# A change to a kernel

A Trainium2 kernel in Tile. Each change is traced through the code before it is run; then its result is given, and at the end why.

## The inputs

From the reference program:

~~~python
D_MODEL = 1024
BATCH = 1
SEQ = 2048
DEPTH = 1
D_MIX = D_MODEL
DN_WIDTH = D_MIX // 2
DN_HEADS = 4
DN_HEAD_DIM = DN_WIDTH // DN_HEADS
CONV_K = 4
DN_CHUNK = 64
SGU_WIDTH = D_MIX - DN_WIDTH
SGU_GROUPS = 4
SGU_GROUP_DIM = SGU_WIDTH // SGU_GROUPS
SGU_CHUNK = 128
IN_COLS = 4 * DN_WIDTH + 2 * DN_HEADS + 2 * SGU_WIDTH
MOE_GROUPS = 8
EXPERTS_PER_GROUP = 8
N_EXPERTS = MOE_GROUPS * EXPERTS_PER_GROUP
TOP_K = 2
D_EXPERT = D_MODEL // 2
MOE_BLOCK = 128
DEEPNORM_ALPHA = (2.0 * DEPTH) ** 0.25
DEEPNORM_BETA = (8.0 * DEPTH) ** -0.25
LN_EPS = 1e-5
RMS_EPS = 1e-6
kernel_name = "hybrid_deltanet_sgu_hmoe_deepnorm"
_first_inputs = setup_inputs
_narrow_inputs = setup_inputs
~~~

The reference program's inputs, by name, type and shape:

~~~text
x: float32 [1, 2048, 1024]
w_in: float32 [1, 1024, 3080]
conv_w: float32 [1, 4, 1536]
a_log: float32 [1, 4]
dt_bias: float32 [1, 4]
dn_norm_w: float32 [1, 128]
sgu_ln_g: float32 [1, 512]
sgu_ln_b: float32 [1, 512]
w_spatial: float32 [1, 4, 128, 128]
b_spatial: float32 [1, 4, 128]
w_out: float32 [1, 1024, 1024]
ln1_g: float32 [1, 1024]
ln1_b: float32 [1, 1024]
w_router_group: float32 [1, 1024, 8]
b_router_group: float32 [1, 8]
w_router_expert: float32 [1, 1024, 64]
b_router_expert: float32 [1, 64]
w_gate: float32 [1, 64, 1024, 512]
w_up: float32 [1, 64, 1024, 512]
w_down: float32 [1, 64, 512, 1024]
ln2_g: float32 [1, 1024]
ln2_b: float32 [1, 1024]
~~~

## The kernel

This version passes the check below. Parts that the changes do not touch are left out, as marked.

~~~python
import math
from contextlib import ExitStack
import numpy as np
import concourse.bass as bass
import concourse.tile as tile
from concourse import mybir
from concourse.masks import make_identity
F32 = mybir.dt.float32
FR = mybir.dt.float32r
BF = mybir.dt.bfloat16
I32 = mybir.dt.int32
U32 = mybir.dt.uint32
AF = mybir.ActivationFunctionType
OP = mybir.AluOpType
AX = mybir.AxisListType
PSUM = bass.MemoryType.PSUM
P = 128
D = 1024
S = 2048
NT = S // P
CH = 512
NCH = S // CH
TPC = CH // P
H = 4
KD = D // P
NE = 64
DE = 512
# ... lines 28 to 31 left out
SENT = 4096
def bc(ap, shape):
    return ap.to_broadcast(shape)
# ... lines 35 to 37 left out
class Threads:
    def __init__(self):
        self.t = 0.0
        self.side = []
    def add(self, gen, prio, delay=0):
        s = [prio, self.t + delay, gen, True]
        self.side.append(s)
        self.side.sort(key=lambda x: x[0])
        return s
    def step(self, s):
        r = next(s[2], None)
        if r is None:
            s[3] = False
            self.side.remove(s)
# ... lines 52 to 55 left out
    def ready(self):
        for s in self.side:
# ... lines 58 to 60 left out
    def main(self, gen):
        for pe in gen:
# ... lines 63 to 65 left out
            while s is not None and n < 2:
# ... lines 67 to 69 left out
    def finish(self, *streams):
        if streams and not any(s[3] for s in streams):
            return
        while any(s[3] for s in (streams or self.side)):
            s = self.ready()
            if s is None:
                s = min(self.side, key=lambda x: x[1])
            self.step(s)
class K:
    def __init__(self, tc, ins, out, scr):
        self.tc, self.nc, self.i, self.out, self.scr = tc, tc.nc, ins, out, scr
    def split(self, hi, lo, src):
        nc = self.nc
        nc.scalar.activation(hi, src, AF.Copy)
        nc.vector.tensor_tensor(lo, src, hi.bitcast(F32), OP.subtract)
    def mm3(self, out, xh, xl, wh, wl, start, stop):
        nc = self.nc
        nc.tensor.matmul(out, xh, wh, start=start, stop=False)
        nc.tensor.matmul(out, xh, wl, start=False, stop=False)
        nc.tensor.matmul(out, xl, wh, start=False, stop=stop)
# ... lines 90 to 97 left out
    def mixer(self, base, keep, moe_load):
        tc, nc, I = self.tc, self.nc, self.i
# ... lines 100 to 105 left out
        WP = 1040
        right = ExitStack()
        left = ExitStack()
        def pool(ctx, name, bufs, side, space=None):
            kw = {"space": space} if space is not None else {}
            return ctx.enter_context(tc.tile_pool(name=name, bufs=bufs, side=side, reuse_waits="tile", **kw))
        fp = pool(right, "m_f", 4, "right")
        tp = pool(right, "m_t", 2, "right")
        sp = pool(right, "m_s", 2, "right")
# ... lines 115 to 117 left out
        cp = pool(left, "m_c", 1, "left")
        xp = pool(left, "m_x", 4, "left")
        wp = pool(left, "m_w", 2, "left")
        bp = pool(left, "m_b", 2, "left")
        ones = cp.tile([P, P], F32, name="ones")
        nc.vector.memset(ones, 1.0)
        tri = cp.tile([P, P], F32, name="tri")
        nc.gpsimd.affine_select(tri, ones, pattern=[[1, P]], compare_op=OP.is_ge, fill=0.0,
                                base=0, channel_multiplier=-1)
        gts = cp.tile([P, P], F32, name="gts")
        nc.gpsimd.affine_select(gts, ones, pattern=[[-1, P]], compare_op=OP.is_gt, fill=0.0,
                                base=0, channel_multiplier=1)
        convw = cp.tile([P, 12, 4], F32, name="convw")
        nc.sync.dma_start(convw, I["conv_w"])
        alog = cp.tile([P, H], F32, name="alog")
        nc.sync.dma_start(alog, I["a_log"].partition_broadcast(P))
        dtb = cp.tile([P, H], F32, name="dtb")
        nc.sync.dma_start(dtb, I["dt_b"].partition_broadcast(P))
        sgg = cp.tile([P, H], F32, name="sgg")
        nc.sync.dma_start(sgg, I["sgu_g"])
        sgb = cp.tile([P, H], F32, name="sgb")
        nc.sync.dma_start(sgb, I["sgu_b"])
        dnw = cp.tile([P, 1], F32, name="dnw")
        nc.sync.dma_start(dnw, I["dn_w"])
        wsT = cp.tile(hb, F32, name="wsT")
        nc.sync.dma_start(wsT, I["w_sp"])
        cst = cp.tile(hb, F32, name="cst")
        nc.sync.dma_start(cst.rearrange("p g t -> p (g t)"), I["b_sp"].partition_broadcast(P))
        zero = cp.tile([P, 512], F32, name="zero")
        fill = cp.tile([P, 512], I32, name="fill")
        blk = {P: ones}
        bm = {}
        id16 = cp.tile([P, CB, CB], F32, name="id16")
        hpos = cp.tile([P, 16], F32, name="hpos")
        carry = cp.tile([P, 12, 3], F32, name="carry")
        St = [sp.tile(hb, F32, name=f"S{z}", bufs=1) for z in range(2)]
        def setup():
            nc.gpsimd.affine_select(wsT, wsT, pattern=[[0, H], [1, P]], compare_op=OP.is_ge, fill=0.0,
                                    base=0, channel_multiplier=-1)
            nc.gpsimd.memset(zero, 0.0)
            nc.gpsimd.memset(fill, SENT)
# ... lines 159 to 161 left out
            for b in (16, 32, 64):
                t = cp.tile([P, P], F32, name=f"blk{b}")
                tv = t.rearrange("p (a c) -> p a c", c=b)
                nc.gpsimd.affine_select(tv, ones.rearrange("p (a c) -> p a c", c=b),
                                        pattern=[[-b, P // b], [0, b]], compare_op=OP.is_ge,
                                        fill=0.0, base=0, channel_multiplier=1)
                nc.gpsimd.affine_select(tv, tv, pattern=[[b, P // b], [0, b]], compare_op=OP.is_ge,
                                        fill=0.0, base=b - 1, channel_multiplier=-1)
                blk[b] = t
            for b in (16, 32, 64):
                t = cp.tile([P, P], F32, name=f"bm{b}")
                nc.vector.tensor_tensor(t, blk[2 * b], blk[b], OP.subtract)
                nc.vector.tensor_tensor(t, t, gts, OP.mult)
                bm[b] = t
            nc.gpsimd.affine_select(id16, bc(ones[:, 0:1].unsqueeze(2), [P, CB, CB]), pattern=[[1, CB], [-1, CB]],
                                    compare_op=OP.is_equal, fill=0.0, base=0, channel_multiplier=0)
            nc.scalar.activation(alog, alog, AF.Exp)
            pr = psd.tile([P, 512], F32, tag="dn", name="prs")
            nc.tensor.matmul(pr, ones, wsT.rearrange("p g t -> p (g t)"), start=True, stop=True)
            for g in range(H):
                nc.vector.scalar_tensor_tensor(cst[:, g, :], pr[:, g * P:(g + 1) * P], sgb[:, g:g + 1], cst[:, g, :],
# ... lines 183 to 192 stand in the diff
        def prefill():
            if prefills:
                dst, src = prefills.pop()
                nc.sync.dma_start(dst.rearrange("p (a b) -> p a b", b=512), src)
        def mask(m):
            return bc(m.unsqueeze(1), hb)
        def rows(v):
            return bc(v.unsqueeze(2), hb)
        class Feed:
            def __init__(f, wp, pieces, parts, depth=2, ahead=1):
                f.parts = parts
                f.wp, f.src, f.raw, f.out, f.depth, f.ahead = wp, list(pieces), [], [], depth, ahead
                f.next_load = f.next_split = f.next_get = 0
            def load(f):
                while f.next_load < len(f.src) and f.next_load < f.next_split + f.depth:
                    ap, n, width, dst = f.src[f.next_load]
                    r = f.wp.tile([P, WP], F32, tag="raw", bufs=f.depth, name="wr")
                    rv = r[:, :n * width].rearrange("p (k n) -> p k n", k=n)
                    nc.sync.dma_start(rv, ap)
                    f.raw.append(rv)
                    f.next_load += 1
            def split(f):
                ap, n, width, dst = f.src[f.next_split]
                if dst is None:
                    hi = f.wp.tile([P, WP], FR, tag="hi", bufs=f.parts, name="whi")[:, :n * width].rearrange("p (k n) -> p k n", k=n)
                    lo = f.wp.tile([P, WP], FR, tag="lo", bufs=f.parts, name="wlo")[:, :n * width].rearrange("p (k n) -> p k n", k=n)
                else:
                    hi, lo = dst()
                f.load()
                self.split(hi, lo, f.raw.pop(0))
                f.out.append((hi, lo))
                f.next_split += 1
                f.load()
            def get(f):
                f.next_get += 1
                while f.next_split < min(len(f.src), f.next_get + f.ahead):
                    f.split()
                return f.out.pop(0)
        def four(lhsT, rhs, name):
            p = psd.tile(hb, F32, tag="dn", name=name)
# ... lines 233 to 235 left out
        def tfour(src, name):
            p = psd.tile(hb, F32, tag="dn", name=name)
            for h in range(H):
                nc.tensor.transpose(p[:, h, :], src(h), ident)
            return p
        def sumsq(pt, out4):
            sq = tp.tile(hb, F32, tag="ta", bufs=5, name="sq")
            nc.scalar.activation(sq, pt, AF.Square)
            nc.vector.tensor_reduce(out4, sq, AX.X, OP.add)
# ... lines 245 to 248 left out
        def xpiece(o, q):
            while len(o.xh) <= q:
                h, l = o.feed.get()
                o.xh.append(h), o.xl.append(l)
        def tokmajor(o, width, fin):
            ws = []
            for u in range(0, TPC, 2):
                ps = [psb.tile([P, 512], F32, tag="big", name="pz") for _ in range(2)]
                for k in range(KD):
                    xpiece(o, k // 2)
                    if len(ws) <= k // 4:
                        ws.append(o.feed.get())
                    hi, lo = ws[k // 4]
                    for z in range(2):
                        ts = slice((u + z) * P, (u + z + 1) * P)
                        self.mm3(ps[z][:, :width], xsl(o.xh, k, ts), xsl(o.xl, k, ts), hi[:, k % 4, :], lo[:, k % 4, :],
                                 k == 0, k == KD - 1)
# ... lines 266 to 268 left out
        def chmajor(o, fin):
            hi, lo = o.feed.get()
            ps = psb.tile([P, 512], F32, tag="big", name="pm")
            for k in range(KD):
                self.mm3(ps, hi[:, k, :], lo[:, k, :], xsl(o.xh, k, slice(0, CH)), xsl(o.xl, k, slice(0, CH)),
                         k == 0, k == KD - 1)
                yield 650
            fin(ps)
        def conv(o, m, out):
            def fin(ps):
                pj = bp.tile([P, CH + 3], F32, tag="pj", name="pj")
                nc.gpsimd.tensor_copy(pj[:, :3], carry[:, m, :])
                nc.scalar.activation(pj[:, 3:], ps, AF.Copy)
                nc.scalar.activation(out, ps, AF.Copy, scale=convw[:, m, 3:4])
# ... lines 283 to 288 left out
        def xtile():
            return (xp.tile([P, 2, CH], FR, tag="xh", name="xh"), xp.tile([P, 2, CH], FR, tag="xl", name="xl"))
        def start(c):
            o = O()
            o.c = c
            xq = [(I["xT"][c, :, 2 * q:2 * q + 2, :], 2, CH, xtile) for q in range(4)]
            wv = [(I["w_v"][0, :, k:k + n, :], n, 260, None) for k, n in GV]
            pcs = [xq[0], wv[0], xq[1], xq[2], wv[1], xq[3]]
            pcs += [(I["w_v"][1, :, k:k + n, :], n, 260, None) for k, n in GV]
            pcs += [(I["w_q"][16 + h], KD, P, None) for h in range(H)]
            pcs += [(I["w_q"][m], KD, P, None) for m in range(16)]
            o.xh, o.xl = [], []
            o.feed = Feed(wp, pcs, 3)
            o.feed.load()
            return o
        def main_a(o, side, done):
            o.ba = sp.tile([P, TPC, 8], F32, tag="ba", name="ba", bufs=1)
            o.uT = bp.tile([P, H, CH], F32, tag="G", name="uT", bufs=1)
            o.vg = [bp.tile([P, 512], F32, tag="kv", name="vg", bufs=5) for _ in range(TPC)]
# ... lines 308 to 316 left out
            gn = side(gate_norm(o), 3, 3000)
# ... lines 318 to 321 left out
            o.gt = side(gating(o), 1, 1000)
        def main_b(o, side, done):
            side(gates(o), 2)
            ks = []
            for h in range(H):
# ... lines 327 to 329 left out
                ks.append(bp.tile([P, CH], F32, tag="kv", name="kT", bufs=5))
                yield from conv(o, h, ks[h])
            kp = side(kprep(o, ks), 1, 6000)
# ... lines 333 to 384 left out
        def gates(o):
# ... lines 386 to 389 left out
            be = sp.tile(sh, F32, tag="be", name="be", bufs=1)
# ... lines 391 to 404 left out
            pg = psd.tile([P, 512], F32, tag="dn", name="pg")
# ... lines 406 to 417 left out
            for t in range(TPC):
                pd = psd.tile([P, 512], F32, tag="dn", name="pd")
# ... lines 420 to 422 left out
                nc.gpsimd.affine_select(d, d, pattern=[[0, H], [1, P]], compare_op=OP.is_ge, fill=0.0,
                                        base=0, channel_multiplier=-1)
                o.dec.append(d)
                yield 860, 0
        def blocks(d):
            return d.rearrange("w b r s -> (b r) w s")
        def kprep(o, ks):
# ... lines 430 to 434 left out
            for t in range(TPC):
                pt = tfour(lambda h: ks[h][:, t * P:(t + 1) * P], "ptk")
# ... lines 437 to 467 left out
        def merge(o):
# ... lines 469 to 514 left out
            for t in range(0, TPC, 2):
# ... lines 516 to 533 left out
                for z in range(2):
                    T = fp.tile(hb, F32, tag="T", name="T")
                    nc.gpsimd.tensor_tensor(T, XY[z][0], o.dec[t + z], OP.mult)
                    o.T[t + z] = T
        def vprep(o, vs):
            o.vb = []
            for t in range(TPC):
                pt = tfour(lambda h: vs[h][:, t * P:(t + 1) * P], "ptv")
# ... lines 542 to 545 left out
        def qprep(o):
            o.rq = rq = sp.tile([P, TPC, H], F32, tag="rq", name="rq")
            for t in range(TPC):
                pt = tfour(lambda h: o.qT[h][:, t * P:(t + 1) * P], "ptq")
# ... lines 550 to 564 left out
        def scan(o):
# ... lines 566 to 576 left out
            for t in range(TPC):
# ... lines 578 to 580 left out
                R = tp.tile(hb, F32, tag="R", bufs=1, name="R")
                nc.vector.tensor_tensor(R, pp, rows(o.eg[:, 0, t, :]), OP.mult)
                nc.vector.tensor_tensor(R, o.vb[t], R, OP.subtract)
                po = four(lambda h: o.qT[h][:, tsl], lambda h: S0[:, h, :], "po")
# ... lines 585 to 588 left out
                pv = four(lambda h: o.T[t][:, h, :], lambda h: R[:, h, :], "pv")
# ... lines 590 to 598 left out
                ro = sp.tile([P, H], F32, tag="ro", name="ro")
# ... lines 600 to 603 left out
                o.outs.append(run.add(out(t, y, ro), 1, 5000))
# ... lines 605 to 609 left out
        for c in range(NCH):
            if prev is not None:
                run.finish(prev.mrg, prev.qp)
                prev.sc = run.add(chain(attn(prev), scan(prev)), 0)
            run.main(main_a(o, run.add, run.finish))
            if prev is not None:
                run.finish(prev.sc)
                run.finish(*prev.outs)
            run.main(main_b(o, run.add, run.finish))
            prev, o = o, (start(c + 1) if c + 1 < NCH else None)
        run.finish(prev.mrg, prev.qp)
        run.finish()
        while prefills:
            prefill()
        left.close()
        cp2 = pool(base, "o_c", 1, "left")
        yp = pool(base, "o_y", 4, "left")
        wp2 = pool(base, "o_w", 2, "left")
        bp2 = pool(base, "o_b", 2, "left")
        sp2 = pool(base, "o_s", 1, "left")
        g1 = cp2.tile([P, D], F32, name="g1")
        nc.sync.dma_start(g1, I["ln1_g"].partition_broadcast(P))
        b1 = cp2.tile([P, D], F32, name="b1")
        nc.sync.dma_start(b1, I["ln1_b"].partition_broadcast(P))
        wr = cp2.tile([P, KD, 72], F32, name="wr")
        nc.sync.dma_start(wr, I["w_r"])
        br = cp2.tile([72, 1], F32, name="br")
        nc.sync.dma_start(br, I["b_r"])
        io64 = cp2.tile([P, NE], F32, name="io64")
        nc.gpsimd.iota(io64, pattern=[[1, NE]], base=0, channel_multiplier=0, allow_small_or_imprecise_dtypes=True)
        tok = cp2.tile([P, NT], I32, name="tok")
        nc.gpsimd.iota(tok, pattern=[[P, NT]], base=0, channel_multiplier=1)
        tokm = cp2.tile([P, NT], F32, name="tokm")
        nc.gpsimd.iota(tokm, pattern=[[P, NT]], base=-SENT, channel_multiplier=1, allow_small_or_imprecise_dtypes=True)
# ... lines 644 to 646 left out
        nc.gpsimd.affine_select(lts, onesb, pattern=[[1, P]], compare_op=OP.is_gt, fill=0.0,
                                base=0, channel_multiplier=-1)
        eacc = cp2.tile([P, NE], BF, name="eacc")
        nc.vector.memset(eacc, 0.0)
        scat = []
        def ytile():
            return (yp.tile([P, 2, CH], FR, tag="yh", name="yh"), yp.tile([P, 2, CH], FR, tag="yl", name="yl"))
        def start_c(c):
            o = O()
            o.c = c
            yq = [(self.scr["yT"][c, :, 2 * q:2 * q + 2, :], 2, CH, ytile) for q in range(4)]
            wq = [(I["w_out"][:, 2 * q:2 * q + 2, z * 512:(z + 1) * 512], 2, 512, None) for z in range(2) for q in range(4)]
            pcs = [p for pr in zip(yq, wq) for p in pr] + wq[4:]
            o.xh, o.xl = [], []
# ... lines 661 to 663 left out
        def main_c(o, side, before):
            for z in range(2):
                zz = slice(z * 512, (z + 1) * 512)
                ps = [psb.tile([P, 512], F32, tag="big", name="po2") for _ in range(TPC)]
                for q in range(4):
                    xpiece(o, q)
                    hi, lo = o.feed.get()
                    if z == 0 and q == 3:
                        if before is not None:
                            run.finish(before)
                        o.xr, o.st = [], []
                        for t in range(TPC):
                            tt = o.c * TPC + t
                            o.xr.append(bp2.tile([P, D], F32, tag="xr", bufs=4, name="xr"))
                            nc.sync.dma_start(o.xr[t], I["x"][tt * P:(tt + 1) * P, :])
                            o.st.append(sp2.tile([P, 2, 6], F32, tag="st", bufs=8, name="st2"))
                    for k in range(2):
                        kk = 2 * q + k
                        for t in range(TPC):
                            ts = slice(t * P, (t + 1) * P)
                            self.mm3(ps[t], xsl(o.xh, kk, ts), xsl(o.xl, kk, ts), hi[:, k, :], lo[:, k, :],
                                     kk == 0, kk == KD - 1)
# ... lines 686 to 689 left out
            o.norm = side(norm(o), 1)
        def norm(o):
            pl = psd.tile([72, CH], F32, tag="dn", name="pl")
            for t in range(TPC):
                tt = o.c * TPC + t
# ... lines 695 to 703 left out
                nc.sync.dma_start(self.scr["h"][tt * P:(tt + 1) * P, :], xr)
                yield 0, 9000
                hT = bp2.tile([P, KD, P], F32, tag="hT", name="hT")
                for z in range(2):
                    pt = tfour(lambda k: xr[:, (4 * z + k) * P:(4 * z + k + 1) * P], "pt")
                    nc.scalar.activation(hT[:, 4 * z:4 * z + 4, :], pt, AF.Copy)
                yield 880, 2500
                for k in range(KD):
                    nc.tensor.matmul(pl[:, t * P:(t + 1) * P], wr[:, k, :], hT[:, k, :], start=k == 0, stop=k == KD - 1)
# ... lines 713 to 716 left out
            pt = psd.tile([P, TPC, 72], F32, tag="dn", name="plt")
            for t in range(TPC):
                nc.tensor.transpose(pt[:, t, :], lT[:, t * P:(t + 1) * P], ident[:72, :72])
            lg = sp2.tile([P, TPC, 72], F32, tag="lg", name="lg")
            nc.scalar.activation(lg, pt, AF.Copy)
            yield 400, 2500
            yield from self.route(o.c, lg, sp2, psd, io64, tok, tokm, onesb, lts, eacc, scat)
        oc, norm_before = start_c(0), None
        prev.sc = run.add(chain(attn(prev), scan(prev)), 0)
        for c in range(NCH):
            if c == NCH - 1:
                run.finish(prev.sc)
                run.finish(*prev.outs)
                right.close()
                keep["ring"] = moe_load()
            run.main(main_c(oc, run.add, norm_before))
            norm_before = oc.norm
            oc = start_c(c + 1) if c + 1 < NCH else None
# ... lines 735 to 742 stand in the diff
        tc, nc = self.tc, self.nc
        T = TPC
        def s3(n, tag, dt=F32):
            return sp.tile([P, T, n], dt, tag=tag, name=tag)
        gm, gi = s3(8, "gm"), s3(8, "gi", U32)
        for t in range(T):
            nc.vector.max(gm[:, t, :], lg[:, t, 0:8])
            nc.vector.max_index(gi[:, t, :], gm[:, t, :], lg[:, t, 0:8])
        gf = s3(1, "gf")
        nc.vector.tensor_copy(gf, gi[:, :, 0:1])
        oh = s3(8, "oh")
        nc.vector.tensor_tensor(oh, bc(io64[:, 0:8].unsqueeze(1), [P, T, 8]), bc(gf, [P, T, 8]), OP.is_equal)
        ex = s3(8, "ex")
        nc.vector.tensor_tensor(ex, lg[:, :, 0:8], bc(gm[:, :, 0:1], [P, T, 8]), OP.subtract)
        nc.scalar.activation(ex, ex, AF.Exp)
        wm = s3(64, "wm")
        for t in range(T):
            nc.vector.tensor_tensor(wm[:, t, :].rearrange("p (g e) -> p g e", g=8),
                                    lg[:, t, 8:72].rearrange("p (g e) -> p g e", g=8),
                                    bc(oh[:, t, :].unsqueeze(2), [P, 8, 8]), OP.mult)
        yield 0, 1000
        wi = s3(8, "wi")
        nc.vector.tensor_reduce(wi, wm.rearrange("p t (g e) -> p t e g", g=8), AX.X, OP.add)
        em, ei = s3(8, "em"), s3(8, "ei", U32)
        for t in range(T):
            nc.vector.max(em[:, t, :], wi[:, t, :])
            nc.vector.max_index(ei[:, t, :], em[:, t, :], wi[:, t, :])
        ee = s3(2, "ee")
        nc.vector.tensor_copy(ee, ei[:, :, 0:2])
        nc.vector.scalar_tensor_tensor(ee, bc(gf, [P, T, 2]), 8.0, ee, OP.mult, OP.add)
        d = s3(1, "d")
        nc.vector.tensor_tensor(d, em[:, :, 1:2], em[:, :, 0:1], OP.subtract)
        nc.scalar.activation(d, d, AF.Exp)
        E1, E2, EB = s3(64, "E1"), s3(64, "E2"), s3(64, "EB", BF)
        ib = bc(io64.unsqueeze(1), [P, T, NE])
        nc.vector.tensor_tensor(E1, ib, bc(ee[:, :, 0:1], [P, T, NE]), OP.is_equal)
        nc.vector.tensor_tensor(E2, ib, bc(ee[:, :, 1:2], [P, T, NE]), OP.is_equal)
        nc.vector.tensor_tensor(EB, E1, E2, OP.add)
        yield 0, 8000
        pp = psd.tile([P, T, NE], F32, tag="dn", name="pp2")
        for t in range(T):
            nc.tensor.matmul(pp[:, t, :], lts, EB[:, t, :], start=True, stop=False)
            nc.tensor.matmul(pp[:, t, :], onesb, eacc, start=False, stop=True)
            nc.vector.tensor_tensor(eacc, eacc, EB[:, t, :], OP.add)
        pg = s3(1, "pg")
        nc.vector.tensor_reduce(pg, ex, AX.X, OP.add)
        nc.vector.reciprocal(pg, pg)
        w2 = s3(2, "w2")
        r = s3(1, "r")
        nc.vector.tensor_scalar(r, d, 1.0, None, op0=OP.add)
# ... lines 793 to 807 stand in the diff
        nc.vector.tensor_reduce(po[:, :, 0:1], E1, AX.X, OP.add)
        nc.vector.tensor_tensor(E2, E2, pp, OP.mult)
        nc.vector.tensor_reduce(po[:, :, 1:2], E2, AX.X, OP.add)
# ... lines 811 to 816 stand in the diff
                ins = nc.gpsimd.indirect_dma_start(
                    out=self.scr["tab"], out_offset=bass.IndirectOffsetOnAxis(ap=row[:, t, j:j + 1].bitcast(U32), axis=0),
                    in_=rec[:, t, j, :], in_offset=None)
                ins = getattr(ins, "ins", ins)
# ... lines 821 to 827 stand in the diff
        tp = ctx.enter_context(tc.tile_pool(name="p3t", bufs=2))
        sp = ctx.enter_context(tc.tile_pool(name="p3s", bufs=4))
        ps_g = ctx.enter_context(tc.tile_pool(name="p3pg", bufs=4, space=PSUM))
        ps_d = ctx.enter_context(tc.tile_pool(name="p3pd", bufs=2, space=PSUM))
        ps_t = ctx.enter_context(tc.tile_pool(name="p3pt", bufs=2, space=PSUM))
# ... lines 833 to 838 stand in the diff
        nc.sync.dma_start(b2, I["ln2_b"].partition_broadcast(P))
# ... lines 840 to 901 stand in the diff
            nc.vector.tensor_scalar(rs[:, 0:1], mv[:, 1:2], LN_EPS, None, op0=OP.add)
            self.rpow(rs[:, 0:1], rs[:, 0:1], 1)
            nc.vector.scalar_tensor_tensor(rs[:, 1:2], mv[:, 0:1], -1.0, rs[:, 0:1], OP.mult, OP.mult)
            o = tp.tile([P, D], F32, tag="o", name="o3")
# ... lines 906 to 979 stand in the diff
    def load(self, i):
        ws = []
        for k in range(12):
            r = self.rp.tile([P, D], F32, tag="raw", name="er")
            self.nc.sync.dma_start(r, self.i["w_e"][ORDER[i], :, k, :])
            ws.append(r)
        return ws
def layout(inputs):
    a = {k: np.asarray(v) for k, v in inputs.items()}
    o = {}
    x = a["x"][0]
    o["x"] = x
    o["xT"] = x.T.reshape(KD, P, NCH, CH).transpose(2, 1, 0, 3)
    w = a["w_in"][0]
    order = np.r_[512:1024, 1024:1536, 0:512, 1536:2048, 2056:2568]
    o["w_q"] = w[:, order].reshape(KD, P, 20, P).transpose(2, 1, 0, 3)
    order = np.r_[2048:2056, 2568:3080]
    o["w_v"] = w[:, order].reshape(KD, P, 2, 260).transpose(2, 1, 0, 3)
    order = np.r_[512:1024, 1024:1536, 0:512]
    o["conv_w"] = a["conv_w"][0][:, order].reshape(4, 12, P).transpose(2, 1, 0)
    o["w_sp"] = a["w_spatial"][0].transpose(2, 0, 1)
    o["b_sp"] = a["b_spatial"][0].reshape(512)
    o["sgu_g"], o["sgu_b"] = (a[n][0].reshape(H, P).T for n in ("sgu_ln_g", "sgu_ln_b"))
    o["dn_w"], o["a_log"], o["dt_b"] = a["dn_norm_w"][0][:, None], a["a_log"][0], a["dt_bias"][0]
    o["w_out"] = a["w_out"][0].reshape(KD, P, D).transpose(1, 0, 2)
    for n in ("ln1_g", "ln1_b", "ln2_g", "ln2_b"):
        o[n] = a[n][0]
    o["w_r"] = np.concatenate([a["w_router_group"][0], a["w_router_expert"][0]], 1).reshape(KD, P, 72).transpose(1, 0, 2)
    o["b_r"] = np.concatenate([a["b_router_group"][0], a["b_router_expert"][0]])[:, None]
    gu = np.concatenate([a["w_gate"][0], a["w_up"][0]], 2).reshape(NE, KD, P, D)
    dn = a["w_down"][0].reshape(NE, DE // P, P, D)
    o["w_e"] = np.concatenate([gu, dn], 1).transpose(0, 2, 1, 3)
    return {k: np.ascontiguousarray(v) for k, v in o.items()}
_IN_ORDER = ["x", "xT", "w_q", "w_v", "conv_w", "w_sp", "b_sp", "sgu_g", "sgu_b", "dn_w", "a_log", "dt_b", "w_out",
             "ln1_g", "ln1_b", "ln2_g", "ln2_b", "w_r", "b_r", "w_e"]
def kernel(**inputs):
    import concourse.bacc as _bacc
    from concourse.bass_utils import run_bass_kernel_spmd as _run
# ... lines 1018 to 1030 stand in the diff
~~~

## The check

Each version is built for the chip and then run in the instruction-level simulator with its race detector on. The run must end, and the outputs must be finite and agree with the reference within bounds. A version can fail by a data race, a semaphore race, a deadlock, NaN or inf, wrong values, a read of memory that it has not written, or a refusal by the build. The simulator fills memory that was never written with NaN and refuses most reads of bytes that still belong to an earlier tile. Tile gives a tile its slot at its first write; tiles of one tag take their slots in the order in which the code first writes them, while other ready work may be reordered; a deadlock over slots is found when the kernel is built.

## Change 1, to the kernel above

~~~diff
--- before.py
+++ after.py
@@ -183,10 +183,9 @@
                                                OP.mult, OP.add)
         prefills = []
         zb = bc(zero.unsqueeze(1), [P, 4, 512])
-        for g in range(8):
-            pv = self.scr["part"][g].rearrange("(p r) c -> p (r c)", p=P)
-            for z in range(8):
-                prefills.append((pv[:, z * 2048:(z + 1) * 2048], zb))
+        pv = self.out[:S, :].rearrange("(p r) c -> p (r c)", p=P)
+        for z in range(8):
+            prefills.append((pv[:, z * 2048:(z + 1) * 2048], zb))
         tv = self.scr["tab"].rearrange("(p r) c -> p (r c)", p=P)
         for z in range(2):
             prefills.append((tv[:, z * 2048:(z + 1) * 2048], bc(fill.unsqueeze(1), [P, 4, 512])))
@@ -735,8 +734,7 @@
         run.finish()
         pc = psd.tile([P, NE], F32, tag="dn", name="pc")
         nc.tensor.matmul(pc, onesb, eacc, start=True, stop=True)
-        nc.vector.tensor_scalar(keep["nb"], pc[0:1, :], 127.0, None, op0=OP.add)
-        nc.vector.tensor_scalar(keep["nb"], keep["nb"], 7, None, op0=OP.arith_shift_right)
+        nc.vector.tensor_scalar(keep["nb"], pc, 127.0, None, op0=OP.add)
         nc.sync.dma_start(keep["slots"], self.scr["tab"][0:P * NE, :].rearrange("(p e) c -> p e c", e=NE))
         psall.close()
     def route(self, c, lg, sp, psd, io64, tok, tokm, onesb, lts, eacc, scat):
@@ -793,15 +791,9 @@
         nc.vector.reciprocal(r, r)
         nc.vector.tensor_tensor(w2[:, :, 0:1], r, pg, OP.mult)
         nc.vector.tensor_tensor(w2[:, :, 1:2], d, w2[:, :, 0:1], OP.mult)
-        cf = s3(2, "cf")
-        nc.vector.tensor_tensor(cf[:, :, 0:1], ee[:, :, 0:1], ee[:, :, 1:2], OP.is_lt)
-        nc.vector.tensor_scalar(cf[:, :, 1:2], cf[:, :, 0:1], -1.0, 1.0, op0=OP.mult, op1=OP.add)
-        nc.vector.tensor_tensor(cf, cf, bc(tokm[:, c * T:(c + 1) * T].unsqueeze(2), [P, T, 2]), OP.mult)
         rec = sp.tile([P, T, 2, 4], I32, tag="rec", bufs=2, name="rec")
         nc.vector.tensor_copy(rec[:, :, :, 0], bc(tok[:, c * T:(c + 1) * T].unsqueeze(2), [P, T, 2]))
         nc.vector.tensor_copy(rec[:, :, :, 1].bitcast(F32), w2)
-        for j in range(2):
-            nc.vector.tensor_scalar(rec[:, :, j, 2:4], cf if j == 0 else cf[:, :, ::-1], float(SENT), None, op0=OP.add)
         yield 500, 0
         po = s3(2, "po")
         nc.vector.tensor_tensor(E1, E1, pp, OP.mult)
@@ -811,6 +803,16 @@
         row = sp.tile([P, T, 2], I32, tag="row", bufs=2, name="row")
         rowv = s3(2, "rowv", I32)
         nc.vector.scalar_tensor_tensor(rowv, po, float(NE), ee, OP.mult, OP.add)
+        key, cf = s3(2, "key"), s3(2, "cf")
+        nc.vector.tensor_scalar(key, po, float(P), float(NE), op0=OP.is_ge, op1=OP.mult)
+        nc.vector.tensor_tensor(key, key, ee, OP.add)
+        nc.vector.tensor_tensor(cf[:, :, 0:1], key[:, :, 0:1], key[:, :, 1:2], OP.is_lt)
+        nc.vector.tensor_scalar(cf[:, :, 1:2], cf[:, :, 0:1], -1.0, 1.0, op0=OP.mult, op1=OP.add)
+        tt = slice(c * T, (c + 1) * T)
+        nc.vector.scalar_tensor_tensor(rec[:, :, :, 2], cf[:, :, ::-1], float(S), bc(tokm[:, tt].unsqueeze(2), [P, T, 2]), OP.mult, OP.add)
+        nc.vector.tensor_scalar(rec[:, :, :, 2], rec[:, :, :, 2], SENT, None, op0=OP.add)
+        nc.vector.tensor_tensor(key, cf[:, :, ::-1], bc(tokm[:, tt].unsqueeze(2), [P, T, 2]), OP.mult)
+        nc.vector.tensor_scalar(rec[:, :, :, 3], key, float(SENT), None, op0=OP.add)
         for t in range(T):
             for j in range(2):
                 nc.gpsimd.tensor_copy(row[:, t, j:j + 1], rowv[:, t, j:j + 1])
@@ -821,7 +823,7 @@
                 for other in scat:
                     tc.declare_no_dep(ins, other, reason="a row of the table belongs to one expert and one position")
                 scat.append(ins)
-    def phase3(self, ctx, keep):
+    def phase3(self, ctx, keep, ring):
         tc, nc, I = self.tc, self.nc, self.i
         cp = ctx.enter_context(tc.tile_pool(name="p3c", bufs=1))
         wp = ctx.enter_context(tc.tile_pool(name="p3w", bufs=3))
@@ -833,6 +835,8 @@
         ident = self.ident
         slots, nb = keep["slots"], keep["nb"]
         NX = 3
+        NL = 33
+        NU = 6
         g2 = cp.tile([P, D], F32, name="g2")
         nc.sync.dma_start(g2, I["ln2_g"].partition_broadcast(P))
         b2 = cp.tile([P, D], F32, name="b2")
@@ -840,62 +844,73 @@
         XG = [cp.tile([P, D], F32, name=f"XG{z}") for z in range(NX)]
         for z in range(NX):
             nc.gpsimd.memset(XG[z], 0.0)
-        rowb = cp.tile([P, 1], I32, name="rowb")
-        nc.gpsimd.iota(rowb, pattern=[[0, 1]], base=0, channel_multiplier=NE)
-        rowi = cp.tile([P, 1], I32, name="rowi")
-        reg = nc.alloc_registers("blocks")
         order = ORDER
+        sums = self.out[:S, :]
         def ioff(ap):
             return bass.IndirectOffsetOnAxis(ap=ap.bitcast(U32), axis=0)
         def gather(xg, idx):
             nc.gpsimd.indirect_dma_start(out=xg, out_offset=None, in_=self.scr["h"], in_offset=ioff(idx[:, 0:1]),
                                          bounds_check=S - 1, oob_is_err=False)
-        def start_f(e, xg, idx):
+        scatters, gathers = [], []
+        def order_free(ins, i, others, every):
+            for j, other in others:
+                if every or (i - j) % 8:
+                    tc.declare_no_dep(ins, other, reason="other rows")
+        def start_f(i, xg, idx):
             f = tp.tile([P, D], F32, tag="f", name="f", bufs=3)
             nc.scalar.activation(f, xg, AF.Copy, scale=ALPHA)
-            nc.gpsimd.indirect_dma_start(out=f, out_offset=None, in_=self.scr["part"][e // 8], in_offset=ioff(idx[:, 3:4]),
-                                         bounds_check=S - 1, oob_is_err=False)
+            if i is None or i >= 8:
+                ins = nc.gpsimd.indirect_dma_start(out=f, out_offset=None, in_=sums, in_offset=ioff(idx[:, 3:4]),
+                                                   bounds_check=S - 1, oob_is_err=False)
+                if i is not None:
+                    ins = getattr(ins, "ins", ins)
+                    order_free(ins, i, scatters, False)
+                    gathers.append((i, ins))
             return f
-        def transp(xg, split):
-            a = tp.tile([P, KD, P], FR if split else F32, tag="xh", name="exh")
-            b = tp.tile([P, KD, P], FR, tag="xl", name="exl") if split else None
+        def transp(xg):
+            a = tp.tile([P, KD, P], FR, tag="xh", name="exh")
+            b = tp.tile([P, KD, P], FR, tag="xl", name="exl")
             for z in range(2):
                 pt = ps_t.tile([P, 4, P], F32, tag="tr", name="ept")
                 for k in range(4):
                     nc.tensor.transpose(pt[:, k, :], xg[:, (4 * z + k) * P:(4 * z + k + 1) * P], ident)
                 zs = slice(4 * z, 4 * z + 4)
-                if split:
-                    self.split(a[:, zs, :], b[:, zs, :], pt)
-                else:
-                    nc.scalar.activation(a[:, zs, :], pt, AF.Copy)
+                self.split(a[:, zs, :], b[:, zs, :], pt)
             return a, b
-        def hidden_a(pg, pu):
+        def gate_up(x, ws, mid=None):
+            xh, xl = x
+            pg = ps_g.tile([P, DE], F32, tag="gu", name="pg3")
+            pu = ps_g.tile([P, DE], F32, tag="gu", name="pu3")
+            for k in range(KD):
+                hi = wp.tile([P, D], FR, tag="hi", name="ehi")
+                lo = wp.tile([P, D], FR, tag="lo", name="elo")
+                self.split(hi, lo, ws[k])
+                self.mm3(pg, xh[:, k, :], xl[:, k, :], hi[:, :DE], lo[:, :DE], k == 0, k == KD - 1)
+                self.mm3(pu, xh[:, k, :], xl[:, k, :], hi[:, DE:], lo[:, DE:], k == 0, k == KD - 1)
+                if k == 2 and mid is not None:
+                    mid()
             sg = tp.tile([P, DE], F32, tag="sg", name="sg")
             nc.scalar.activation(sg, pg, AF.Silu)
             nc.vector.tensor_tensor(sg, sg, pu, OP.mult)
             return sg
-        def hidden_b(sg):
+        def down(sg, ws):
             pt = ps_t.tile([P, 4, P], F32, tag="tr", name="hpt")
             for k in range(4):
                 nc.tensor.transpose(pt[:, k, :], sg[:, k * P:(k + 1) * P], ident)
             hT = tp.tile([P, 4, P], F32, tag="hT", name="hT3")
             nc.scalar.activation(hT, pt, AF.Copy)
-            return hT
-        def down(hT, ws, pool=ps_d, tag="dn"):
-            pd = [pool.tile([P, 512], F32, tag=tag, name="epd") for _ in range(2)]
+            pd = [ps_d.tile([P, 512], F32, tag="dn", name="epd") for _ in range(2)]
             for k in range(4):
                 for z in range(2):
                     nc.tensor.matmul(pd[z], hT[:, k, :], ws[8 + k][:, z * 512:(z + 1) * 512], start=k == 0, stop=k == 3)
             return pd
-        def finish(e, pd, f, idx):
+        def finish(i, pd, f, idx):
             w = idx[:, 1:2].bitcast(F32)
             st = sp.tile([P, 2, 6], F32, tag="st", name="st3")
             for z in range(2):
                 zz = slice(z * 512, (z + 1) * 512)
                 nc.vector.scalar_tensor_tensor(f[:, zz], pd[z], w, f[:, zz], OP.mult, OP.add)
                 nc.vector.bn_stats(st[:, z, :], f[:, zz])
-            nc.gpsimd.indirect_dma_start(out=self.scr["part"][e // 8], out_offset=ioff(idx[:, 2:3]), in_=f, in_offset=None,
-                                         bounds_check=S - 1, oob_is_err=False)
             mv = sp.tile([P, 2], F32, tag="mv", name="mv3")
             nc.vector.bn_aggr(mv, st)
             rs = sp.tile([P, 2], F32, tag="rs", name="rs3")
@@ -906,74 +921,123 @@
             nc.scalar.activation(o, f, AF.Identity, bias=rs[:, 1:2], scale=rs[:, 0:1])
             nc.vector.tensor_tensor(o, o, g2, OP.mult)
             nc.gpsimd.tensor_tensor(o, o, b2, OP.add)
-            nc.gpsimd.indirect_dma_start(out=self.out, out_offset=ioff(idx[:, 3:4]), in_=o, in_offset=None,
-                                         bounds_check=S - 1, oob_is_err=False)
+            last = sp.tile([P, 1], I32, tag="last", name="last")
+            nc.vector.tensor_scalar(last, idx[:, 3:4], S, None, op0=OP.is_lt)
+            nc.vector.copy_predicated(f, bc(last, [P, D]), o)
+            ins = nc.gpsimd.indirect_dma_start(out=self.out, out_offset=ioff(idx[:, 2:3]), in_=f, in_offset=None,
+                                               bounds_check=2 * S - 1, oob_is_err=False)
+            if i is not None:
+                ins = getattr(ins, "ins", ins)
+                order_free(ins, i, scatters, True)
+                order_free(ins, i, gathers, True)
+                scatters.append((i, ins))
         def sl(i):
             return slots[:, order[i], :]
+        FI = AF.Copy
+        ov = cp.tile([P, NE], F32, name="ov")
+        cum = [cp.tile([P, NE], F32, name=f"cum{z}") for z in range(2)]
+        nc.vector.tensor_scalar(nb, nb, 7, None, op0=OP.arith_shift_right)
+        nc.vector.tensor_copy(ov, nb)
+        nc.vector.tensor_scalar(ov, ov, -1.0, 0.0, op0=OP.add, op1=OP.max)
+        src = ov
+        for z in range(6):
+            d, n = cum[z % 2], 1 << z
+            nc.vector.tensor_copy(d[:, :n], src[:, :n])
+            nc.vector.tensor_tensor(d[:, n:], src[:, n:], src[:, :NE - n], OP.add)
+            src = d
+        nov = cp.tile([P, 1], I32, name="nov")
+        nc.vector.tensor_copy(nov, src[:, NE - 1:NE])
+        el = cp.tile([P, NL + 1], F32, name="el")
+        bl = cp.tile([P, NL + 1], F32, name="bl")
+        li = cp.tile([P, NL + 1], F32, name="li")
+        nc.gpsimd.iota(li, pattern=[[1, NL + 1]], base=0, channel_multiplier=0, allow_small_or_imprecise_dtypes=True)
+        for z in range(0, NL + 1, 16):
+            n = min(16, NL + 1 - z)
+            t = tp.tile([P, D], F32, tag="o", name="o3").rearrange("p (l e) -> p l e", e=NE)[:, :n]
+            full = [P, n, NE]
+            nc.vector.tensor_tensor(t, bc(src.unsqueeze(1), full), bc(li[:, z:z + n].unsqueeze(2), full), OP.is_le)
+            nc.vector.tensor_reduce(el[:, z:z + n], t, AX.X, OP.add)
+            nc.vector.tensor_tensor(t, t, bc(ov.unsqueeze(1), full), OP.mult)
+            nc.vector.tensor_reduce(bl[:, z:z + n], t, AX.X, OP.add)
+        nc.vector.scalar_tensor_tensor(bl, bl, -1.0, li, OP.mult, OP.add)
+        pt64 = cp.tile([P, 1], F32, name="pt64")
+        nc.gpsimd.iota(pt64, pattern=[[0, 1]], base=P * NE, channel_multiplier=NE, allow_small_or_imprecise_dtypes=True)
+        nc.vector.scalar_tensor_tensor(bl, bl, float(P * NE), bc(pt64, [P, NL + 1]), OP.mult, OP.add)
+        lists = [cp.tile([P, NL + 1, 13], I32, name=f"lists{z}") for z in range(2)]
+        wrow = cp.tile([P, 12], F32, name="wrow")
+        nc.gpsimd.iota(wrow, pattern=[[1, 12]], base=0, channel_multiplier=12, allow_small_or_imprecise_dtypes=True)
+        nc.vector.tensor_tensor(lists[0][:, :, 12], bl, el, OP.add)
+        nc.vector.scalar_tensor_tensor(lists[0][:, :, :12], bc(el.unsqueeze(2), [P, NL + 1, 12]), float(P * 12),
+                                       bc(wrow.unsqueeze(1), [P, NL + 1, 12]), OP.mult, OP.add)
+        tix = cp.tile([P, NU, 4], I32, name="tix")
+        nc.vector.memset(tix, SENT)
+        def table(ix, ls):
+            nc.gpsimd.indirect_dma_start(out=ix, out_offset=None, in_=self.scr["tab"], in_offset=ioff(ls[:, 12:13]),
+                                         bounds_check=S * NE - 1, oob_is_err=False)
         wss = keep["ring"]
         fs = {}
         for i in range(2):
             gather(XG[i], sl(i))
-        fs[0] = start_f(order[0], XG[0], sl(0))
-        x0 = transp(XG[0], True)
+        fs[0] = start_f(0, XG[0], sl(0))
+        x = transp(XG[0])
         pend = None
         for i in range(NE):
-            e = order[i]
             ws = wss.pop(i)
-            xh, xl = x0
             if i + 1 < NE:
                 if i + 1 not in wss:
                     wss[i + 1] = self.load(i + 1)
-                fs[i + 1] = start_f(order[i + 1], XG[(i + 1) % NX], sl(i + 1))
+                fs[i + 1] = start_f(i + 1, XG[(i + 1) % NX], sl(i + 1))
             if i + 2 < NE:
                 gather(XG[(i + 2) % NX], sl(i + 2))
-            pg = ps_g.tile([P, DE], F32, tag="gu", name="pg3")
-            pu = ps_g.tile([P, DE], F32, tag="gu", name="pu3")
-            for k in range(KD):
-                hi = wp.tile([P, D], FR, tag="hi", name="ehi")
-                lo = wp.tile([P, D], FR, tag="lo", name="elo")
-                self.split(hi, lo, ws[k])
-                self.mm3(pg, xh[:, k, :], xl[:, k, :], hi[:, :DE], lo[:, :DE], k == 0, k == KD - 1)
-                self.mm3(pu, xh[:, k, :], xl[:, k, :], hi[:, DE:], lo[:, DE:], k == 0, k == KD - 1)
-                if k == 2 and pend is not None:
-                    finish(*pend)
-            sg = hidden_a(pg, pu)
+            sg = gate_up(x, ws, (lambda p=pend: finish(*p)) if pend else None)
             if i + 1 < NE:
-                x0 = transp(XG[(i + 1) % NX], True)
-            pd = down(hidden_b(sg), ws)
-            pend = (e, pd, fs.pop(i), sl(i))
-            nc.regs_load(reg, nb[0:1, e:e + 1])
-            n = nc.snap(reg, min_val=0, max_val=NT)
-            with tc.If(n > 1):
-                nc.vector.tensor_scalar(rowi, rowb, float(P * NE + e), None, op0=OP.add)
-                with tc.For_i(1, n, 1):
-                    ix = sp.tile([P, 4], I32, tag="ix", name="ix", bufs=1)
-                    nc.gpsimd.indirect_dma_start(out=ix, out_offset=None, in_=self.scr["tab"], in_offset=ioff(rowi))
-                    nc.vector.tensor_scalar(rowi, rowi, float(P * NE), None, op0=OP.add)
-                    xg = XG[i % NX]
-                    gather(xg, ix)
-                    f = start_f(e, xg, ix)
-                    xT, _ = transp(xg, False)
-                    pg = ps_g.tile([P, DE], F32, tag="gu", name="pg4")
-                    pu = ps_g.tile([P, DE], F32, tag="gu", name="pu4")
-                    for k in range(KD):
-                        nc.tensor.matmul(pg, xT[:, k, :], ws[k][:, :DE], start=k == 0, stop=k == KD - 1)
-                        nc.tensor.matmul(pu, xT[:, k, :], ws[k][:, DE:], start=k == 0, stop=k == KD - 1)
-                    finish(e, down(hidden_b(hidden_a(pg, pu)), ws, ps_g, "gu"), f, ix)
+                x = transp(XG[(i + 1) % NX])
+            pend = (i, down(sg, ws), fs.pop(i), sl(i))
+            if i == 8:
+                for l in range(NU):
+                    table(tix[:, l, :], lists[0][:, l, :])
         finish(*pend)
+        ring.close()
+        reg = nc.alloc_registers("blocks")
+        nc.regs_load(reg, nov[0:1, 0:1])
+        n = nc.snap(reg, min_val=0, max_val=32)
+        rp = ctx.enter_context(tc.tile_pool(name="p3l", bufs=1, side="right", reuse_waits="tile"))
+        wl = [[rp.tile([P, D], F32, name=f"wl{z}_{k}") for k in range(12)] for z in range(2)]
+        we = I["w_e"].rearrange("e p k n -> (e p k) n")
+        def fetch(z, ls, xg, idx):
+            gather(xg, idx)
+            for k in range(12):
+                nc.gpsimd.indirect_dma_start(out=wl[z][k], out_offset=None, in_=we, in_offset=ioff(ls[:, k:k + 1]),
+                                             bounds_check=NE * P * 12 - 1, oob_is_err=False)
+        def block(z, xg, idx):
+            f = start_f(None, xg, idx)
+            finish(None, down(gate_up(transp(xg), wl[z]), wl[z]), f, idx)
+        for l in range(NU):
+            with tc.If(n > l):
+                if l == 0:
+                    fetch(0, lists[0][:, 0, :], XG[0], tix[:, 0, :])
+                if l + 1 < NU:
+                    fetch((l + 1) % 2, lists[0][:, l + 1, :], XG[(l + 1) % NX], tix[:, l + 1, :])
+                block(l % 2, XG[l % NX], tix[:, l, :])
+        with tc.If(n > NU):
+            with tc.For_i(NU, n, 1):
+                nc.vector.tensor_copy(lists[1], lists[0])
+                nc.vector.tensor_copy(lists[0][:, :NL], lists[1][:, 1:])
+                table(tix[:, 0, :], lists[0][:, NU - 1, :])
+                fetch(0, lists[0][:, NU - 1, :], XG[0], tix[:, 0, :])
+                block(0, XG[0], tix[:, 0, :])
     def run(self):
         tc = self.tc
         with ExitStack() as ctx:
             cp = ctx.enter_context(tc.tile_pool(name="base", bufs=1, side="left"))
             self.consts(cp)
-            keep = {"nb": cp.tile([1, NE], I32, name="nb"), "slots": cp.tile([P, NE, 4], I32, name="slots")}
+            keep = {"nb": cp.tile([P, NE], I32, name="nb"), "slots": cp.tile([P, NE, 4], I32, name="slots")}
             ring = ExitStack()
             with ExitStack() as base:
                 with tc.manual_schedule():
                     self.mixer(base, keep, lambda: self.ring(ring))
             with ExitStack() as c3:
-                self.phase3(c3, keep)
-            ring.close()
+                self.phase3(c3, keep, ring)
     def ring(self, ctx):
         self.rp = ctx.enter_context(self.tc.tile_pool(name="p3r", bufs=25, side="right", reuse_waits="tile"))
         return {i: self.load(i) for i in range(2)}
@@ -1018,13 +1082,12 @@
     arrays = layout(inputs)
     nc = _bacc.Bacc("TRN2", target_bir_lowering=False, num_devices=1)
     ins = {k: nc.dram_tensor("in_" + k, v.shape, F32, kind="ExternalInput").ap() for k, v in arrays.items()}
-    out = nc.dram_tensor("out_0", (S, D), F32, kind="ExternalOutput").ap()
+    out = nc.dram_tensor("out_0", (2 * S, D), F32, kind="ExternalOutput").ap()
     with tile.TileContext(nc) as tc:
         scr = {"yT": tc.dram_tile([NCH, P, KD, CH], F32, name="scr_yT"),
                "h": tc.dram_tile([S, D], F32, name="scr_h"),
-               "part": [tc.dram_tile([S, D], F32, name=f"scr_part{g}") for g in range(8)],
                "blk": [tc.dram_tile([TPC * H, 8, 16, 16], F32, name=f"scr_blk{z}") for z in range(3)],
                "tab": tc.dram_tile([S * NE, 4], I32, name="scr_tab")}
         K(tc, ins, out, scr).run()
     r = _run(nc, [{"in_" + k: v for k, v in arrays.items()}], core_ids=[0])
-    return r.results[0]["out_0"].reshape(1, S, D)
+    return r.results[0]["out_0"][S:].reshape(1, S, D)
~~~

### Trace

1. The diff by hunk.
 - Prefills: eight zero fills go to `self.out[:S, :]` instead of 64 to `part`; the two `tab` fills stay.
 - `nb` takes all 128 rows of `pc`; the shift by 7 moves to `phase3`.
 - `route`: `cf` moves after `po`; new tag `key`; `rec` columns 2 and 3 change meaning.
 - `phase3` takes `ring`. Partial sums live in `out` rows 0..2047, with `order_free` around gathers and scatters.
 - `finish` has one scatter, `last` and `copy_predicated`.
 - New tiles `ov`, `cum`, `el`, `bl`, `li`, `lists`, `tix`, and `wl` in a right-side pool after `ring.close()`.
 - Overflow blocks run after the main loop. `out` has 4096 rows, and rows `[S:]` are returned.

2. Prefill shapes. `out[:S]` viewed as `(p r) c` gives 16 rows of 1024, so 16384 columns per partition, which is 8 × 2048. Each destination becomes `[P, 4, 512]`, matching `zb`. Ten entries replace 66; `if prefills` guards early exhaustion and `while prefills: prefill()` drains the rest before `left.close()` ends `zero` and `fill`. Closed.

3. Are the scatter and gather indices right? `tokm` is tok − 4096. Column 2 is `cf[::-1]`·2048 + tok − 4096, then + `SENT`: tok for the earlier expert, tok + 2048 for the later. Column 3 is tok for the later and 4096 for the earlier. With key0 < key1, `cf` is (1, 0), reversed (0, 1): j = 0 is earlier and j = 1 later. Both columns and the negative intermediate fit int32, and fp32 arithmetic is exact below 2^24, as the Trainium skill states for VectorE. Empty table rows hold 4096 everywhere: the bounds 2047 and 4095 both drop them.

4. Does `key` follow the execution order? It adds 64 when `po >= 128`, so overflow positions follow all first blocks; otherwise expert number decides. `po`, `ee` and `tokm` are complete before `key`. The new lines reuse `key` for column 3 only after both comparisons. `key` adds 32 bytes per buffer. `ORDER` itself is left out. What remains printed is `% 8`, the group rule `ee = 8*gf + ei`, and the earlier `part[e // 8]` chain with `ee` comparisons. These fit one expert per group in each run of eight, ascending within a group.

5. Main loop trips. At i = 0 `start_f(1)` skips the gather, since 1 < 8. First experts of a group in their first block have the smallest key, so column 3 is 4096 for all of them and the skipped gather loses nothing. At i = 7 `start_f(8)` gathers; scatters 0..5 have been issued, and scatter 0 is the same group, with (8 − 0) % 8 = 0, so that dependency stays. At i = 62 `start_f(63)` keeps 55, 47, ..., 7. At i = 63 no gather is issued.

6. Are the dropped orders real conflicts? A scatter writes sum rows of tokens for which its expert is earlier, and final rows above 2047. Another scatter never names the same destination, because each (token, earlier/later) pair occurs once. A gather j already issued reads sum rows whose later expert is j; their one writer is an earlier expert of that group, ordered before j. A later scatter therefore writes other rows. Empty lanes read and write nothing. The passing `tab` scatters use the same declaration, and the declared reason holds row by row.

7. The Trainium skill warns that two DMAs are not ordered by queue, so the retained RAW wait matters. No `declare_no_dep` names a same-group scatter against a gather, so tracking emits that wait. Nor does any name the prefills. Whether Tile tracks a raw external output as it does a `dram_tile` is not printed; the explicit removal of such edges presupposes that it does.

8. `f` has three slots: at trip i, f(i−1), f(i) and f(i+1) live. Slot three comes from f(i−2), whose scatter was issued during trip i−1. The gather waits only on scatters at least eight experts back. No cycle arises. `pd` is one pair: `mid` consumes the previous pair inside `gate_up` before `down` asks for banks.

9. `finish`: `last` is 1 where column 3 < 2048. Activation reads `f` into `o`, two passes finish `o`, then `copy_predicated` puts `o` over `f` for later rows. Operands are SBUF on VectorE, the mask is I32 `[P, 1]` broadcast. The write to `f` follows the ScalarE read by tracking. Zero XG rows give variance 0 plus `LN_EPS`, finite. Partial rows keep ALPHA·h + w·y; later rows overwrite ALPHA·h by the gathered partial, so ALPHA·h is counted once.

10. Block lists. `pc` is matmul output on all 128 rows, so every row of `nb` is written before the shift. `ov` is max(blocks − 1, 0). Six doubling steps, 1 to 32, give the inclusive sum in `cum[1]`, alternating so no step overlaps its source. For ov = (2, 0, 1, ...): cum = (2, 2, 3, ...); l = 0 and 1 give el 0, bl 0 and 1; l = 2 gives el 2, bl 0. Table row is (bl + 1)·8192 + 64p + e, position 128(bl + 1) + p. Weight row is e·1536 + 12p + k, matching `(e p k)`. The loop over z takes 16, 16, 2 entries, and 16·64 = 1024 fits an `o` tile.

11. Past the end, el = 64: weight rows from 98304 exceed 98303 and are skipped, and that `wl` is not used since the next `If` fails. Is unwritten `wl` ever read? Taken block l has l < n, so its fetch ran in the previous taken `If` with el below 64. `table` may read a wrong in-range row there, but `tab` is fully filled and the result is unused by any block. `tix` is memset first.

12. The `For_i` from 6: the first shift moves original entry 6 to index 5, which is `NU - 1`. `lists[1]` is fully written before its read. Entry count: 4096 assignments give under 32 extra blocks, and the lists hold 34. `fetch(0)` precedes `block(0)`; rewrites of `tix`, `XG[0]` and `wl[0]` wait on the readers traced before the loop by tracking, and on the previous trip's readers by the back edge's drain and barriers.

13. Space. `wl` is 24 × 4 = 96 KiB in the bytes of the closed ring of 25 × 4 = 100 KiB. Reuse goes through tile release waits. Left growth is about 5 KiB, with phase 3 near 197 KiB against about 208; the unseen constants are the remainder. `ring.close()` in `run` is gone, so it closes once.

14. Integer immediates `SENT` and `S` go to `add` and `is_lt` on I32 inputs; values up to 4096 are exact under an fp32 or an integer reading. No printed rule refuses them.

15. Weighing. The riskiest access is the gather from `sums` beside unordered scatters into the same tensor; the line `if every or (i - j) % 8:` keeps the one edge that the data needs. Second is `wl` first written within an `If`. No step reaches a certain fault; the leftover doubt is raw-output tracking and detector granularity. The forecast is that the check passes.

Verdict before the run: it passes the check (chance of passing: 70 in 100).

### Result

The version passed the check.

## Why change 1 passed

A near version deadlocked:

~~~text
DeadlockException: Deadlock detected!
Tile er_21674 (needed by I-21670, BassTileConditionalBlock from kernel.py::1021) is waiting for a slot of tag 'raw' of pool 'p3r' (bufs=25); only 24 of that tag's slots are held (by er_21282, er_21286, er_21290, er_21294, er_21298, er_21302, er_21306, er_21310, er_21314, er_21318, er_21322, er_21326, er_21478, er_21482, er_21486, er_21490, er_21494, er_21498, er_21502, er_21506, er_21510, er_21514, er_21518, er_21522), but this control-flow block can't start until as many are free as its body uses.
If the tiles on a line above must be live at the same time, raise bufs= for their tag or give some of them another tag.
[cut]
~~~

From that version to this one:

~~~diff
--- before.py
+++ after.py
@@ -824,5 +824,5 @@
                     tc.declare_no_dep(ins, other, reason="a row of the table belongs to one expert and one position")
                 scat.append(ins)
-    def phase3(self, ctx, keep):
+    def phase3(self, ctx, keep, ring):
         tc, nc, I = self.tc, self.nc, self.i
         cp = ctx.enter_context(tc.tile_pool(name="p3c", bufs=1))
@@ -975,13 +975,4 @@
             nc.gpsimd.indirect_dma_start(out=ix, out_offset=None, in_=self.scr["tab"], in_offset=ioff(ls[:, 12:13]),
                                          bounds_check=S * NE - 1, oob_is_err=False)
-        def reload(ls):
-            we = I["w_e"].rearrange("e p k n -> (e p k) n")
-            ws = []
-            for k in range(12):
-                r = self.rp.tile([P, D], F32, tag="raw", name="er")
-                nc.gpsimd.indirect_dma_start(out=r, out_offset=None, in_=we, in_offset=ioff(ls[:, k:k + 1]),
-                                             bounds_check=NE * P * 12 - 1, oob_is_err=False)
-                ws.append(r)
-            return ws
         wss = keep["ring"]
         fs = {}
@@ -1007,29 +998,33 @@
                     table(tix[:, l, :], lists[0][:, l, :])
         finish(*pend)
+        ring.close()
         reg = nc.alloc_registers("blocks")
         nc.regs_load(reg, nov[0:1, 0:1])
         n = nc.snap(reg, min_val=0, max_val=32)
-        def block(ws, xg, idx):
+        rp = ctx.enter_context(tc.tile_pool(name="p3l", bufs=1, side="right", reuse_waits="tile"))
+        wl = [[rp.tile([P, D], F32, name=f"wl{z}_{k}") for k in range(12)] for z in range(2)]
+        we = I["w_e"].rearrange("e p k n -> (e p k) n")
+        def fetch(z, ls, xg, idx):
+            gather(xg, idx)
+            for k in range(12):
+                nc.gpsimd.indirect_dma_start(out=wl[z][k], out_offset=None, in_=we, in_offset=ioff(ls[:, k:k + 1]),
+                                             bounds_check=NE * P * 12 - 1, oob_is_err=False)
+        def block(z, xg, idx):
             f = start_f(None, xg, idx)
-            finish(None, down(gate_up(transp(xg), ws), ws), f, idx)
-        def level(l, ws):
-            nxt = None
-            if l + 1 < NU:
-                gather(XG[(l + 1) % NX], tix[:, l + 1, :])
-                nxt = reload(lists[0][:, l + 1, :])
-            block(ws, XG[l % NX], tix[:, l, :])
-            with tc.If(n > l + 1):
+            finish(None, down(gate_up(transp(xg), wl[z]), wl[z]), f, idx)
+        for l in range(NU):
+            with tc.If(n > l):
+                if l == 0:
+                    fetch(0, lists[0][:, 0, :], XG[0], tix[:, 0, :])
                 if l + 1 < NU:
-                    level(l + 1, nxt)
-                else:
-                    with tc.For_i(NU, n, 1):
-                        nc.vector.tensor_copy(lists[1], lists[0])
-                        nc.vector.tensor_copy(lists[0][:, :NL], lists[1][:, 1:])
-                        table(tix[:, 0, :], lists[0][:, NU - 1, :])
-                        gather(XG[0], tix[:, 0, :])
-                        block(reload(lists[0][:, NU - 1, :]), XG[0], tix[:, 0, :])
-        with tc.If(n > 0):
-            gather(XG[0], tix[:, 0, :])
-            level(0, reload(lists[0][:, 0, :]))
+                    fetch((l + 1) % 2, lists[0][:, l + 1, :], XG[(l + 1) % NX], tix[:, l + 1, :])
+                block(l % 2, XG[l % NX], tix[:, l, :])
+        with tc.If(n > NU):
+            with tc.For_i(NU, n, 1):
+                nc.vector.tensor_copy(lists[1], lists[0])
+                nc.vector.tensor_copy(lists[0][:, :NL], lists[1][:, 1:])
+                table(tix[:, 0, :], lists[0][:, NU - 1, :])
+                fetch(0, lists[0][:, NU - 1, :], XG[0], tix[:, 0, :])
+                block(0, XG[0], tix[:, 0, :])
     def run(self):
         tc = self.tc
@@ -1043,6 +1038,5 @@
                     self.mixer(base, keep, lambda: self.ring(ring))
             with ExitStack() as c3:
-                self.phase3(c3, keep)
-            ring.close()
+                self.phase3(c3, keep, ring)
     def ring(self, ctx):
         self.rp = ctx.enter_context(self.tc.tile_pool(name="p3r", bufs=25, side="right", reuse_waits="tile"))
~~~

The deciding rule, as the near version's message puts it for tag `raw`: this control-flow block can't start until as many of that tag's slots are free as its body uses.

There, `reload` made twelve new `raw` tiles per block. `level` held `ws` and `nxt`, then opened the next `tc.If` inside itself. The message counts 24 of 25 slots held, in two runs of twelve, with `er_21674` waiting. One slot is free. The body, with the levels nested in it, wants at least another set, and a set is twelve. The message names a `BassTileConditionalBlock` but not its nesting level. The even spacing from `er_21282` to `er_21478` to `er_21674` makes three consecutive levels likely.

The passing version makes no `tile()` call for the loaded weights in a block; the slots are still taken at the first writes, in `fetch` inside an If, but no other tile competes for them. `wl = [[rp.tile([P, D], F32, name=f"wl{z}_{k}") for k in range(12)] for z in range(2)]` names 24 tiles once, each with its own tag in a `bufs=1` pool. `fetch` rewrites the same tiles, and the Ifs are siblings. A block therefore never needs a third set.

`ring.close()` before that pool returns 25 × 4 = 100 KiB, into which the 96 KiB of `wl` fits. `self.phase3(c3, keep, ring)` makes the early close possible, and the old close in `run` goes with it.

On a chip. No chip run of this version is shown, and a pass in the simulator leaves that open.

The trace in hindsight. The forecast was right. Steps 11 and 13 came nearest: both look at `wl`, but by unwritten reads and bytes. No step counts slots at a control block's entry.

Step 8 is false: "waits only on scatters at least eight experts back". The gather also follows its own activation, whose `f` slot needs scatter i−2 done, and the fills of `out[:S]`.

Step 7 is false as worded: "No `declare_no_dep` names a same-group scatter against a gather". `order_free(ins, i, gathers, True)` names every earlier gather, so scatter 8 is freed from gather 8; between the main loop's gathers and scatters only the edge from a same-group scatter to a later gather is left undeclared, and that is the edge the data needs.

Step 11 is false for l = 0: "its fetch ran in the previous taken `If`". `if l == 0:` fetches in the same `If`.

Step 4 rested on the left-out `ORDER`, step 7 on unprinted tracking of `out`, and step 13's 197 KiB on a partial total. The pass settles these for this build and simulator run only.

To carry over. When tiles are allocated inside nested `tc.If` or `tc.For_i` bodies, count per tag the slots held by tiles that the body does not use plus the tiles that the body and the bodies nested in it use (at most `bufs`) against `bufs`; a byte total does not show that shortage.
